# A change to a kernel

A Trainium2 kernel in raw Bass. Each change is traced through the code before it is run; then its result is given, and at the end why.

## The inputs

From the reference program:

~~~python
D_MODEL = 1024
BATCH = 1
SEQ = 256
DEPTH = 2
PLE_DIM = 256
DIFF_HEADS = 8
DIFF_HEAD_DIM = 64
DIFF_V_DIM = 2 * DIFF_HEAD_DIM
MLA_HEADS = 8
MLA_Q_RANK = 384
MLA_KV_RANK = 256
MLA_NOPE_DIM = 64
MLA_ROPE_DIM = 32
MLA_V_DIM = 64
ROPE_THETA = 10000.0
REL_BUCKETS = 32
REL_MAX_DIST = 128
DENSE_FF = 2816
N_EXPERTS = 8
TOP_K = 2
EXPERT_FF = 3584
EXPERT_BLOCK = 128
Q_BLOCK = 128
EPS = 1e-5
DEEPNORM_ALPHA = (2.0 * DEPTH) ** 0.25
DEEPNORM_BETA = (8.0 * DEPTH) ** -0.25
N_DENSE = (DEPTH + 1) // 2
N_MOE = DEPTH // 2
DIFF_Q_COLS = DIFF_HEADS * 2 * DIFF_HEAD_DIM
DIFF_K_COLS = DIFF_HEADS * 2 * DIFF_HEAD_DIM
DIFF_V_COLS = DIFF_HEADS * DIFF_V_DIM
GATE_COLS = 2 * D_MODEL
IN_SIZES = (DIFF_Q_COLS, DIFF_K_COLS, DIFF_V_COLS, MLA_Q_RANK, MLA_KV_RANK, MLA_ROPE_DIM, GATE_COLS)
IN_SPLIT_IDX = [sum(IN_SIZES[:j + 1]) for j in range(len(IN_SIZES) - 1)]
IN_COLS = sum(IN_SIZES)
GRID_W = 64
EPS_2 = 1e-6
A_HEADS = 8
A_KV_HEADS = 2
A_HEAD_DIM = 64
A_BLOCK = 128
def setup_inputs(seed=0):
    out = dict(first_inputs(seed))
    for name, value in second_inputs(seed + 1).items():
        if name != "x":
            out[name + "_2"] = value
    return out
def setup_inputs(seed=0):
    import zlib
    import numpy as np
    out = dict(_drawn_inputs(seed))
    spreads = {}
    factors = {'b_gate': 4.847,
     'diff_subln_g': 3.43,
     'mla_q_norm_g': 4.995,
     'mla_kv_norm_g': 7.088,
     'q_norm_g_2': 8.0,
     'k_norm_g_2': 8.0}
    for name, (base, spread) in spreads.items():
        noise = np.random.default_rng([zlib.crc32(name.encode()), seed]).standard_normal(out[name].shape)
        drawn = base * np.exp(spread * noise) if base else spread * noise
        out[name] = jnp.asarray(drawn.astype(out[name].dtype))
    for name, factor in factors.items():
        out[name] = (out[name] * factor).astype(out[name].dtype)
    return out
~~~

## The kernel

This version passes the check below. Parts that the changes do not touch are left out, as marked.

~~~python
import math
from contextlib import ExitStack
from dataclasses import dataclass
import concourse.bass as bass
from concourse import mybir
from concourse.alu_op_type import AluOpType as ALU
F32 = mybir.dt.float32
F32R = mybir.dt.float32r
I32 = mybir.dt.int32
I16 = mybir.dt.int16
ACT = mybir.ActivationFunctionType
AX = mybir.AxisListType
# ... lines 13 to 41 left out
    def up(self, name, *keys, by=1):
        if name not in self.sems:
            self.sems[name] = self.new(name)
        self.n[name] = self.n.get(name, 0) + by
        for key in keys:
            self.found[key] = (self.sems[name], self.n[name])
        return self.sems[name], by
    def at(self, *key):
        if self.known is None:
            return None, 0
        return self.known[key]
    def counted(self):
        self.known, self.found, self.n = self.found, {}, {}
class Memory:
# ... lines 56 to 77 left out
    def first(self, t, hl, c):
# ... lines 79 to 120 left out
        with ExitStack() as c0:
# ... lines 122 to 124 left out
            with ExitStack() as c1:
                self.hT = hl("hT", [128, 22, 256], c1)
                self.tmp, self.sgm = t("tmp", [128, 1024], F32, c1), t("sgm", [128, 1024], F32, c1)
# ... lines 128 to 142 left out
        with ExitStack() as c0:
            self.gate, self.mask = t("gate", [128, 2, 8], F32, c0), t("mask", [128, 2, 8], F32, c0)
            self.pos, self.cnt = t("pos", [128, 2, 8], F32, c0), t("cnt", [1, 8], I32, c0)
            with ExitStack() as c1:
                self.fg1, self.fb1 = t("fg", [128, 1024], F32, c1), t("fb", [128, 1024], F32, c1)
            self.xs, self.iota = hl("xs", [128, 2, 1024], c0), t("iota", [128, 256], I16, c0)
            self.sel, self.selg = t("sel", [128, 2, 256], F32R, c0), t("selg", [128, 2, 256], F32, c0)
            self.selgT = t("selgT", [128, 2, 256], F32, c0)
            with ExitStack() as c1:
                self.pf1, self.pTe1, self.gE1, self.gP1 = self.ple(t, hl, c1)
                self.lgt, self.rv = t("lgt", [128, 2, 8], F32, c1), t("rv", [128, 8], F32, c1)
                self.ky, self.oh = t("ky", [128, 2, 8], F32, c1), t("oh", [128, 2, 2, 8], F32, c1)
                self.mm, self.kx = t("mm", [128, 2, 2], F32, c1), t("kx", [128, 2], F32, c1)
                self.g12, self.tri = t("g12", [128, 3, 2], F32, c1), t("tri", [128, 2, 128], F32, c1)
            self.hTe, self.hb = hl("hTe", [128, 28, 256], c0), t("hb", [128, 2, 2, 512], F32, c0)
    def second(self, t, hl, c):
        with ExitStack() as c0:
            self.gm, self.odn = t("gm", [128, 4, 2, 512], F32, c0), t("odn", [128, 2, 8, 64], F32, c0)
            with ExitStack() as c1:
                self.bd = t("bd", [128, 2, 32], F32, c1)
                self.qkv = t("qkv", [128, 3, 2, 512], F32, c1)
                self.mk, self.ng = t("mk", [128, 18, 64], F32, c1), t("ng", [128, 64], F32, c1)
                with ExitStack() as c2:
                    self.grid(t, hl, c2)
                with ExitStack() as c2:
                    self.delta(t, c2)
            self.md, self.obT3 = t("md", [128, 2, 1024], F32, c0), hl("obT2", [128, 4, 256], c0)
            self.mT2 = hl("mT2", [128, 8, 256], c0)
        self.hT2 = hl("hT2", [128, 22, 256], c)
        self.cwf, self.sgf = t("cwf", [128, 44, 3], F32, c), t("sgf", [128, 4, 256], F32, c)
        self.ci = [t("ci0", [128, 4, 258], F32, c)]
        with ExitStack() as c0:
            self.gn, self.hrm = t("gn", [128, 1024], F32, c0), t("hrm", [128, 2, 1024], F32, c0)
        self.ci += [t("ci1", [128, 4, 258], F32, c)]
        self.co = [[t(f"co{k}{n}", [128, 4, 256], F32, c) for k in range(2)] for n in range(2)]
    def grid(self, t, hl, c):
        self.ob2 = t("ob2", [128, 2, 512], F32, c)
        self.sqd = t("sqd", [128, 16, 64], F32, c)
        self.sgd = self.sqd[:, :, :].rearrange("p (c k) n -> p c (k n)", c=4)
        with ExitStack() as c1:
            self.qk, self.sqa = t("qka", [128, 2, 10, 64], F32, c1), t("sqa", [128, 4, 320], F32, c1)
            self.gr, self.gg = t("gr", [128, 2, 2, 32], F32, c1), t("gga", [128, 2, 64], F32, c1)
# ... lines 185 to 191 stand in the diff
            self.sg_, self.pT2 = t("sg_", [128, 2, 2, 512], F32, c1), t("pT2", [128, 2, 2, 512], F32, c1)
            self.mxg, self.smg = t("mxg", [128, 2, 4], F32, c1), t("smg", [128, 2, 4], F32, c1)
        self.oaT2 = hl("oaT2", [128, 4, 256], c)
    def delta(self, t, c):
        two = lambda name, shape: [t(f"{name}{d}", shape, F32, c) for d in range(2)]
        self.dsm, self.gt = t("sm4", [128, 4, 2, 16], F32, c), t("gt", [128, 2, 2, 8], F32, c)
        self.S = [t(f"S{k}", [128, 2, 4, 64], F32, c) for k in range(2)]
        self.u, self.dwT, self.qdT = two("u", [128, 512]), two("wT", [128, 4, 128]), two("qdT", [128, 4, 128])
        self.R, self.W, self.Q = two("R", [128, 8, 128]), two("W", [128, 2, 512]), two("Q", [128, 512])
        self.E = [r[:, 0:4, :].rearrange("p a b -> p (a b)") for r in self.R]
        self.A = [[self.gm[:, 1, d, :] for d in range(2)], two("A", [128, 512])]
        self.qkT = [[t(f"qkT{tt}{d}", [128, 512], F32, c) for d in range(2)] for tt in range(2)]
        self.kd = two("kd", [128, 512])
        self.zs = t("zs", [128, 2, 512], F32, c)
class Gemm:
    def __init__(self, stage, x, W, form, kt, n0, w, needs=()):
        self.stage, self.x, self.form, self.kt, self.n0, self.w, self.needs = stage, x, form, kt, n0, w, needs
        self.split = self.fresh = self.early = None
        if form == "b":
            self.units = [(W, 0, kt, n0 + c, min(256, w - c)) for c in range(0, w, 256)]
        else:
            self.units = [(W, k, min(4, kt - k), n0, w) for k in range(0, kt, 4)]
class Plan:
    def __init__(self, a, m, lead=True):
        self.a, self.m, self.slot, self.gemms, self.order = a, m, {}, {}, []
        for i in range(2):
            self.mixer(i)
            self.ffn(i)
        for l in range(2):
            self.mixer2(l)
            self.ffn2(l)
        self.units, self.unit, self.end = [], {}, []
        held = set(JOINT.values())
        for step in self.order:
            late = step[0] in ("ln", "rms", "out") and step[1] in held
            if step[0] == "u":
                self.unit[step[1:]] = len(self.units)
                self.units.append(self.gemms[step[1]].units[step[2]])
                late = step[1] in JOINT and step[2] == len(self.gemms[step[1]].units) - 1
            self.end.append(len(self.units) + (step[0] == "soon") - late - AHEAD * (step[0] == "embed"))
# ... lines 232 to 235 left out
    def mixer(self, i):
# ... lines 237 to 240 left out
        for nm, n0 in (("q", 0), ("k", 1024)):
            for cb in range(2):
                job += self.gemm((nm, i, cb), "qkv", m.xT, W, "b", 8, n0 + 512 * cb, 512, xt)
        for cb in range(2):
            job += self.gemm(("v", i, cb), "qkv", m.xT, W, "a", 8, 2048 + 512 * cb, 512, xt)
# ... lines 246 to 312 left out
    def ffn(self, i):
# ... lines 314 to 316 left out
        for cb in range(2):
            if i == 0:
                pg.append(self.gemm(("pg", i, cb), "ple", m.xT, a["w_ple_gate"][i], "a", 8, 512 * cb, 512, xt))
# ... lines 320 to 359 left out
    def mixer2(self, l):
# ... lines 361 to 365 left out
        for j in range(3):
            din.append(self.gemm(("dc", l, j), "conv", m.xT, W, "b", 8, 768 + 512 * j, 512, xt))
# ... lines 368 to 375 left out
        tap = lambda j, *k: [("tap", l, j, k_) for k_ in k]
# ... lines 377 to 382 left out
        o += [u[4], ("gT", l), u[5], gs[0], gs[1]] + tap(0, 0, 1) + [u[6], gt[0]] + tap(0, 2, 3)
        o += [u[7], gp[0]] + tap(0, 4) + [("sig", l, 0), gs[2], ("silu", l, 0), u[8], gt[1], ("ctr", l, 0)] + tap(1, 0, 1)
        o += [u[9], gp[1], gs[3]] + tap(1, 2, 3) + [u[10], u[11], gt[2]] + tap(1, 4) + [("sig", l, 1)] + tap(2, 0) + [("silu", l, 1)] + tap(2, 1)
        o += [u[12], ("ctr", l, 1), gp[2], gt[3], ("qks", l)] + tap(2, 2)
        o += [u[13], gp[3]] + tap(2, 3, 4) + [("sig", l, 2), ("silu", l, 2), ("qkn", l), zb[1][0], ("obT2", l), ("ctr", l, 2), zb[1][1]]
# ... lines 388 to 442 left out
        self.at = k.counts.at
        self.prev, self.next_unit, self.tiles = None, 0, 2
    def up(self, name, *keys):
        sem, by = self.c.up(name, *keys)
        self.prev = (sem, self.c.n[name])
        return sem, by
# ... lines 449 to 495 left out
        self.prev, self.next_unit = state
class Tensor(Engine):
# ... lines 498 to 521 left out
    def do(self, step):
        what, a = step[0], step[1:]
        if what == "u":
            self.unit(*a)
        elif what == "embed":
            self.e.wait_ge(*self.at("ld", "ident"))
            for t in range(2):
                self.normed("x0", t)
        elif what == "tables":
            ps = self.fill(("step",), ("dt",))
            self.e.wait_ge(*self.at("ld", "tb"))
            self.e.wait_ge(*self.at("ld", "step"))
# ... lines 534 to 575 left out
        elif what == "pT":
            self.e.wait_ge(*self.at("ld", "pf", a[0]))
# ... lines 578 to 588 left out
        elif what == "ctr":
            self.conv_turn(*a)
        elif what == "gT":
            self.e.wait_ge(*self.at("grope", a[0], 1))
# ... lines 593 to 602 left out
        elif what in ("dd", "de", "kq", "gram", "qkT", "t0", "lq", "lu", "du", "s1", "s2"):
# ... lines 604 to 735 left out
    def normed(self, tag, t):
        if tag[0] == "n" or tag[0:2] == "f2":
            self.tile("ln", self.m.hrm, tag, t, ("rms", tag, t, 0), ("rms", tag, t, 1))
        elif tag != "f1":
            self.tile("ln", self.m.x, tag, t, *([("ld", "x", t)] * 2 if tag == "x0" else [("ln", tag, t, c) for c in range(2)]))
# ... lines 741 to 748 left out
    def awake(self, ps, n):
        wide = self.m.ident[:, :].unsqueeze(1).broadcast_to([128, 4, 128])
        for k in range(n):
            self.e.matmul(ps[:, 0:512], self.m.ident[:, :], wide, start=True, stop=True)
# ... lines 753 to 873 left out
    def count_tokens(self):
# ... lines 875 to 877 left out
        e.wait_ge(*self.at("ld", "tri"))
# ... lines 879 to 924 left out
    def conv_turn(self, l, j):
        e, m = self.e, self.m
        key = ("ctr", l, j)
        ps = self.fill(key, key)
        e.wait_ge(*self.at("cv", l, j))
        for q in range(2):
            for k in range(4):
                ins = e.transpose(ps[:, q * 512 + k * 128:q * 512 + k * 128 + 128], m.cv[j][:, k, q * 128:q * 128 + 128],
# ... lines 933 to 973 left out
        if what in ("dd", "de", "kq", "gram", "qkT"):
# ... lines 975 to 979 left out
    def delta_front(self, what, l, t=0, d=0):
        e, m = self.e, self.m
        key = (what, l, t, d) if what in ("de", "qkT") else (what, l, t) if what != "dd" else (what, l)
        if what == "dd":
            e.wait_ge(*self.at("ld", "mk", l))
# ... lines 985 to 994 left out
            for c in range(2):
                ins = e.matmul(v(ALL, 512 * c + 64), m.mk[64 * c:64 * c + 64, 2, 0:1].broadcast_to([64, 128]), g(c),
# ... lines 997 to 1003 left out
        elif what == "kq":
# ... lines 1005 to 1007 left out
            for j in range(2):
                for r_ in range(4):
                    ins = e.transpose(ps[:, j * 512 + r_ * 128:j * 512 + r_ * 128 + 128],
                                      m.qkv[:, 1 - j, t, r_ * 128:r_ * 128 + 128], m.ident[:, :])
# ... lines 1012 to 1091 left out
        first, S = step == 0 and n == 0, m.S[n % 2]
# ... lines 1093 to 1159 left out
class Scalar(Engine):
# ... lines 1161 to 1178 left out
    def do(self, step):
        e, m, what, a = self.e, self.m, step[0], step[1:]
# ... lines 1181 to 1187 left out
        elif what == "tables":
            e.activation(m.pick[:, :, :], m.ident[:, :].unsqueeze(2).broadcast_to([128, 128, 32]), ACT.Copy) \
# ... lines 1190 to 1231 left out
        elif what == "gates":
            c = slice(2 * a[1], 2 * a[1] + 2)
            e.wait_ge(*self.at("ev", "g", a[0], 2 * a[1] + 1))
            e.activation(m.g[:, c], m.g[:, c], ACT.Sigmoid).then_inc(*self.up("a_gate", ("gate",) + a))
# ... lines 1236 to 1239 left out
        elif what == "mT":
            self.high("merge", ("mT",) + a, bands(self.psum("mT", *a), 4), m.mT[0][:, 4 * a[1]:4 * a[1] + 4, :])
        elif what == "ln":
            self.layernorm(a[0])
        elif what == "pT":
            dst = m.pTe if a[0] == 0 else m.pTe1
            self.high("ple", ("pT",) + a, bands(self.psum("pT", *a), 4)[:, 0:2, :], dst[0][:, :, :])
        elif what == "route":
            e.wait_ge(*self.at("g12"))
            e.activation(m.g12[:, 0, :], m.g12[:, 0, :], ACT.Exp).then_inc(*self.up("a_route", ("gexp",)))
        elif what == "rows":
            for t in range(2):
                e.wait_ge(*self.at("ln", "m1", t))
            e.activation(m.xs[0][:, :, :], m.x[:, :, :], ACT.Copy).then_inc(*self.up("a_route", ("xsh",)))
        elif what == "counts":
            e.wait_ge(*self.at("cnt"))
            self.count = [e.value_load(m.cnt[0:1, ex:ex + 1], min_val=0, max_val=256) for ex in range(8)]
        elif what == "gather":
            for d0 in (0, 4):
                key = ("xg", a[0], 0, d0)
                e.wait_ge(*self.at("full", *key))
                e.activation(m.xT[0][:, d0:d0 + 4, :], bands(self.psum(*key), 4), ACT.Copy) \
                    .then_inc(*self.up("a_moe", key))
        elif what == "turn":
            e.wait_ge(*self.at("full", "turn", a[0]))
            e.activation(m.selgT[:, :, :], bands(self.psum("turn", a[0]), 4)[:, 0:2, :], ACT.Copy) \
                .then_inc(*self.up("a_moe", ("selgT", a[0])))
        elif what == "across":
            ex, cb = a
            n = 128 * self.tiles
            e.wait_ge(*self.at("full", "ac", ex, cb))
            e.activation(m.hTe[0][:, 4 * cb:4 * cb + 4, 0:n], bands(self.psum("ac", ex, cb), 4)[:, :, 0:n], ACT.Copy) \
                .then_inc(*self.up("a_moe", ("hiT", "hTe", ex, cb)))
        elif what == "rms":
            self.rms(a[0])
        elif what == "sig":
            e.wait_ge(*self.at("tap", *a))
            e.activation(m.sgd, m.cv[a[1]][:, :, :], ACT.Sigmoid).then_inc(*self.up("a_conv", ("tsg",) + a))
        elif what == "ctr":
            e.wait_ge(*self.at("full", "ctr", *a))
            e.activation(m.qkv[:, a[1]], bands(self.psum("ctr", *a)), ACT.Copy).then_inc(*self.up("a_conv", ("ctr",) + a))
        elif what == "gn":
            self.root((("gn8", "gn2")[a[2]],) + a[0:2])
        elif what == "gT":
            for nm, dst, n, scale in (("gTq", m.qT2, 4, 0.125), ("gTk", m.kT2, 2, 1.0)):
                e.wait_ge(*self.at("full", nm, *a))
                e.activation(dst[:, :, :], bands(self.psum(nm, *a), 4)[:, 0:n, :], ACT.Copy, scale=scale) \
                    .then_inc(*self.up("a_grid", (nm,) + a))
        elif what == "gs":
            self.soft("grid", m.sg_, m.mxg, m.smg, a[1] % 2, ((0, 0, 256), (1, 256, 256)), ("gmx",) + a, ("gexp",) + a,
                      bands(self.psum("gs", *a)))
        elif what == "gt":
            e.wait_ge(*self.at("full", "gt", *a))
            e.activation(m.pT2[:, a[1] % 2, :, :], bands(self.psum("gt", *a)), ACT.Copy) \
                .then_inc(*self.up("a_grid", ("gt",) + a))
        elif what == "obT2":
            self.high("grid", ("obT2",) + a, bands(self.psum("obT2", *a), 4), m.oaT2[0][:, :, :])
        elif what == "qkn":
            self.root(("qk", a[0]))
        elif what in ("dd", "de", "kq", "qkT", "t0", "lq", "du", "s2"):
            self.delta(what, *a)
        elif what == "zsig":
            e.wait_ge(*self.at("ev", "zb", *a, 1))
            e.activation(m.zs[:, :, :], m.odn[:, :, :, :].rearrange("p t h n -> p t (h n)"), ACT.Sigmoid) \
                .then_inc(*self.up("a_delta", ("zsg",) + a))
        elif what == "dend":
            self.root(("out", a[0]))
        elif what == "odT":
            e.wait_ge(*self.at("full", "odT", *a))
            for y, b, q in MIXED:
                e.activation(blocks_of(m.obT3[0])[:, :, q], mixed(self.psum("odT", *a))[:, :, y, b], ACT.Copy) \
                    .then_inc(*self.up("hi_merge2", ("hiT", "odT", y) + a))
        elif what == "mdT":
            self.high("merge2", ("mdT",) + a, bands(self.psum("mdT", *a), 4), m.mT2[0][:, 4 * a[1]:4 * a[1] + 4, :])
        elif what == "fend":
# ... lines 1315 to 1317 left out
    def product(self, g, G):
        e, m, nm = self.e, self.m, g[0]
        if nm in ("bo", "bd", "wo", "w2", "w3", "e3", "oat", "od", "wo2", "dn"):
            if nm == "w3":
                cb, n = g[1], G.w // 128
                e.wait_ge(*self.at("ev", "w3", cb))
                e.activation(m.hT[0][:, 4 * cb:4 * cb + n, :],
                             m.tmp[:, 0:2 * G.w].rearrange("p (k n) -> p k n", n=256), ACT.Copy) \
# ... lines 1326 to 1337 left out
        elif nm in ("cq", "ck"):
# ... lines 1339 to 1350 left out
        elif nm == "w1":
            if g[1]:
                e.wait_ge(*self.at("ev", "w3", g[1] - 1))
            e.activation(m.sgm[:, 0:2 * G.w], ps[:, 0:2 * G.w], ACT.Sigmoid).then_inc(*self.up("a_ffn", ("sgm", g[1])))
# ... lines 1355 to 1357 left out
        elif nm == "pg":
            if g[2]:
                e.wait_ge(*self.at("py", g[1], 0))
            e.activation(m.gE[:, :, :], bands(ps), ACT.Sigmoid).then_inc(*self.up("a_ple", ("ev",) + g))
        elif nm == "pr":
# ... lines 1363 to 1367 left out
            e.activation(m.gE1[:, :, o:THIRD], bands(ps)[:, :, o:THIRD], ACT.Sigmoid).then_inc(*self.up("a_ple", ("ev",) + g))
        elif nm == "e1":
# ... lines 1370 to 1374 left out
            e.activation(m.hb[:, cb % 2, 0:self.tiles, :], bands(ps)[:, 0:self.tiles, :], ACT.Sigmoid) \
# ... lines 1376 to 1379 left out
        elif nm == "dc":
            if g[2] == 2:
                e.wait_ge(*self.at("tap", g[1], 0))
            e.activation(m.cin[g[2] % 2][:, :, 2:258], bands(ps, 4), ACT.Copy).then_inc(*self.up("a_conv", ("ev",) + g))
        elif nm == "zb":
# ... lines 1385 to 1390 left out
            ins.then_inc(*self.up("a_conv", ("ev",) + g))
            if k == 0:
                self.beta(g)
        elif nm == "gm":
            e.activation(m.gm[:, (g[2] + 2) % 4], bands(ps), ACT.Sigmoid).then_inc(*self.up("a_gate2", ("ev",) + g))
# ... lines 1396 to 1402 left out
        elif nm == "up":
            _, l, cb, k = g
            n = G.w // 128
            if (cb, k) == (0, 0):
                e.wait_ge(*self.at("ld", "cwf", l))
# ... lines 1408 to 1420 left out
    def convolved(self, l, cb, k):
        e, m, co = self.e, self.m, self.m.co[cb % 2]
        n = min(512, 2816 - 512 * cb) // 128
        if k == 0:
# ... lines 1425 to 1427 left out
            e.activation(m.sgf[:, 0:n, :], co[0][:, 0:n, :], ACT.Sigmoid).then_inc(*self.up("a_ffn2", ("fsg", l, cb)))
# ... lines 1429 to 1432 left out
    def beta(self, g):
        e, m, l = self.e, self.m, g[1]
        e.wait_ge(*self.at("ld", "al1", l))
        e.wait_ge(*self.at("ld", "al0", l))
# ... lines 1437 to 1442 left out
        e.activation(m.bd[:, :, 0:16], m.bd[:, :, 0:16], ACT.Sigmoid).then_inc(*self.up("a_beta", ("beta", l)))
# ... lines 1444 to 1448 left out
    def soft(self, stage, s, mx, sm, b, parts, ready, key, src=None):
        src = s[:, b] if src is None else src
# ... lines 1451 to 1546 left out
    def copy(self, full, key, dst, o, n, parts=0):
        src = self.psum(*full)[:, o:o + n]
# ... lines 1549 to 1551 left out
class Vector(Engine):
# ... lines 1553 to 1563 left out
    def rsqrt(self, key, dst, src, scale, eps, post=1.0):
# ... lines 1565 to 1572 left out
    def do(self, step):
        e, m, what, a = self.e, self.m, step[0], step[1:]
# ... lines 1575 to 1600 left out
        elif what == "ms":
            b = a[1] % 2
            mb = m.cmask[:, :].unsqueeze(1).broadcast_to([128, 2, 384])
# ... lines 1604 to 1646 left out
            self.route()
        elif what == "count":
            self.count_tokens()
        elif what == "counts":
            self.gated(1)
            self.select(0)
        elif what == "select":
            self.select(a[0])
        elif what == "gather":
            if a[0] == 0:
                self.gated(2)
            for d0 in (0, 4):
                key = ("xg", a[0], 1, d0)
                e.wait_ge(*self.at("full", *key))
                e.tensor_copy(m.xT[1][:, d0:d0 + 4, :], bands(self.psum(*key), 4)).then_inc(*self.up("d_moe", key))
            if a[0] == 0:
                self.counts()
        elif what == "across":
            ex, cb = a
            n = 128 * self.tiles
            self.low("moe", ("hTe", ex, cb), bands(self.psum("ac", ex, cb), 4)[:, :, 0:n], m.hTe,
                     (ALL, slice(4 * cb, 4 * cb + 4), slice(0, n)))
        elif what == "scatter" and a != (7, 1):
            yy = m.y1[:, :, 512 * a[1]:512 * a[1] + 512]
            e.wait_ge(*self.prev)
            e.wait_ge(*self.at("full", "sc", *a))
            e.tensor_tensor(yy, yy, bands(self.psum("sc", *a)), ALU.add).then_inc(*self.up("d_moe", ("y",) + a))
        elif what == "rms":
            self.rms(a[0])
        elif what == "out":
            for t in range(2):
                self.add_tile(("dn", 1, 1), t)
        elif what == "cstart":
            for k in range(2):
                e.memset(m.cin[k][:, :, 0:2], 0.0)
# ... lines 1682 to 1688 stand in the diff
            e.tensor_tensor(cv, cv, m.sgd, ALU.mult).then_inc(*self.up("d_conv", ("cv",) + a))
        elif what == "gn":
            self.grid_norm(*a)
        elif what == "gr":
            self.grid_rope(*a)
        elif what == "gs":
            b = a[1] % 2
            e.wait_ge(*self.at("full", "gs", *a))
            ps = bands(self.psum("gs", *a))
            for q in range(2):
                ins = e.tensor_reduce(m.mxg[:, b, q::2], ps[:, :, 256 * q:256 * q + 256], AX.X, ALU.max, negate=True)
            ins.then_inc(*self.up("d_grid", ("gmx",) + a))
        elif what == "gt":
            b = a[1] % 2
            e.wait_ge(*self.at("gexp", *a))
            e.reciprocal(m.smg[:, b, :], m.smg[:, b, :]).then_inc(*self.up("d_grid"))
        elif what == "gp":
            self.heads_out("grid", ("gp",) + a, m.smg, m.ob2, ("ob2",) + a)
        elif what == "obT2":
            self.low("grid", ("obT2",) + a, bands(self.psum("obT2", *a), 4), m.oaT2, (ALL, ALL, ALL))
        elif what == "qks":
            e.wait_ge(*self.at("ctr", a[0], 1))
            for j in range(2):
                x3 = m.qkv[:, j].rearrange("p t (h n) -> p (t h) n", n=64)
                e.wait_ge(*self.prev)
                e.tensor_tensor(m.sqd[:, :, :], x3, x3, ALU.mult).then_inc(*self.up("d_grid"))
                e.wait_ge(*self.prev)
                e.reduce_sum(m.rs[:, 16 * j:16 * j + 16], m.sqd[:, :, :], AX.X).then_inc(*self.up("d_grid"))
            e.wait_ge(*self.prev)
            for j, scale in ((0, 64.0), (1, 1.0)):
                r = m.rs[:, 16 * j:16 * j + 16]
                ins = e.tensor_scalar(r, r, scale, scale * 1e-6, ALU.mult, ALU.add)
            ins.then_inc(*self.up("d_root", ("rs", "qk", a[0])))
        elif what == "qkn":
            e.wait_ge(*self.at("sqrt", "qk", a[0]))
            e.reciprocal(m.rs[:, 0:32], m.rs[:, 0:32]).then_inc(*self.up("d_root"))
            e.wait_ge(*self.prev)
            for j in range(2):
                x3 = m.qkv[:, j].rearrange("p t (h n) -> p (t h) n", n=64)
                ins = e.tensor_tensor(x3, x3, m.rs[:, 16 * j:16 * j + 16].unsqueeze(2).broadcast_to([128, 16, 64]), ALU.mult)
            ins.then_inc(*self.up("d_grid", ("qkn", a[0])))
        elif what in ("dd", "de", "gram", "M0", "lu", "dr", "du"):
            self.delta(what, *a)
        elif what in ("s1", "s2"):
# ... lines 1733 to 1753 left out
    def tables(self):
        e, m = self.e, self.m
        e.wait_ge(*self.at("ld", "pq"))
        e.wait_ge(*self.at("ld", "pk"))
# ... lines 1758 to 1774 left out
        e.wait_ge(*self.at("ld", "own"))
        e.wait_ge(*self.at("ld", "cmask"))
        e.wait_ge(*self.at("full", "step"))
        e.tensor_tensor(m.dtf[:, :, :], self.psum("step")[:, 0:8].unsqueeze(1).broadcast_to([128, 4, 8]),
                        m.own[:, 0:4].unsqueeze(2).broadcast_to([128, 4, 8]), ALU.mult).then_inc(*self.up("d_table"))
# ... lines 1780 to 1784 left out
    def put_bias(self, i):
        e, m, ps = self.e, self.m, self.psum("far", i)
        e.wait_ge(*self.at("full", "bias", i))
        if i < 8:
# ... lines 1789 to 1791 left out
            mask = m.cmask[:, :].rearrange("p (a n) -> p a n", a=3)[:, 0:3:2, k].unsqueeze(1).broadcast_to([128, 8, 2, 16])
        else:
# ... lines 1794 to 1796 left out
            mask = m.cmask[:, k].unsqueeze(1).broadcast_to([128, 8, 32])
# ... lines 1798 to 1800 left out
    def angles(self):
        e, m = self.e, self.m
        e.wait_ge(*self.at("ld", "invf"))
# ... lines 1804 to 1816 left out
        src = m.ang
# ... lines 1818 to 1834 left out
    def latent_norm(self, i):
        e, m = self.e, self.m
        e.wait_ge(*self.at("ev", "ck", i))
        for nm, dst, n, g, gn, o in (("cq", m.cq, 384, m.gq, "gq", 0), ("ck", m.ck, 256, m.gk, "gk", 2)):
# ... lines 1839 to 1844 left out
            e.wait_ge(*self.at("ld", gn, i))
# ... lines 1846 to 1849 left out
    def rope(self, i):
# ... lines 1851 to 1855 left out
        for t in range(2):
            for src, nh in ((q4[:, t, :, 64:96], 8), (m.ck[:, t, 256:288].unsqueeze(1), 1)):
                cs = m.cos[:, t, :].unsqueeze(1).broadcast_to([128, nh, 16])
                sn = m.sin[:, t, :].unsqueeze(1).broadcast_to([128, nh, 16])
# ... lines 1860 to 1869 left out
            e.tensor_copy(m.kk[:, t, :, 64:96], m.ck[:, t, 256:288].unsqueeze(1).broadcast_to([128, 8, 32])) \
# ... lines 1871 to 1876 left out
    def heads_out(self, stage, full, sm, ob, key):
# ... lines 1878 to 1881 left out
        for q in range(2):
            po = bands(self.psum(*full))[:, :, (1 - q) * 64:(1 - q) * 64 + 64]
            oo = ob[:, 1 - q, 128 * hp:128 * hp + 128].rearrange("p (m n) -> p m n", m=2)
            rb = sm[:, b, q::2].unsqueeze(2).broadcast_to([128, 2, 64])
            ins = e.tensor_tensor(oo, po, rb, ALU.mult)
        ins.then_inc(*self.up("d_" + stage, key))
    def products_of_lambda(self, i):
        e, m = self.e, self.m
        for k in range(4):
            e.wait_ge(*self.at("ld", "lq", i, k))
# ... lines 1892 to 1902 left out
    def diff_scores(self, i, h):
# ... lines 1904 to 1906 left out
        bb = m.bias[:, h, :].unsqueeze(1).broadcast_to([128, 2, 384])
# ... lines 1908 to 1926 left out
    def diff_norm(self, i):
# ... lines 1928 to 1937 left out
        e.tensor_tensor(o16, o16, r.unsqueeze(2).broadcast_to([128, 16, 128]), ALU.mult).then_inc(*self.up("d_diff"))
        e.wait_ge(*self.prev)
        e.wait_ge(*self.at("ld", "sg", i))
        e.tensor_tensor(o16, o16, m.sg[:, :].unsqueeze(1).broadcast_to([128, 16, 128]), ALU.mult) \
            .then_inc(*self.up("d_diff", ("dnorm", i)))
    def layernorm(self, tag):
# ... lines 1944 to 1950 left out
        for t in range(2):
# ... lines 1952 to 1964 left out
            if t == 0:
                e.wait_ge(*self.at("ld", gn, i))
                e.wait_ge(*self.at("ld", bn, i))
# ... lines 1968 to 2001 left out
    def product(self, g, G):
# ... lines 2003 to 2005 left out
        if nm in ("q", "k", "v", "cq", "ck", "uq", "ukv", "pp", "pr", "e2", "dc", "gm", "qa", "ka"):
# ... lines 2007 to 2020 left out
        if nm == "g":
            for t in range(2):
                e.wait_ge(*self.at("ld", "g", *g[1:], t))
# ... lines 2024 to 2028 left out
        elif nm in ("bd", "od"):
# ... lines 2030 to 2046 left out
        elif nm in ("wo2", "dn"):
# ... lines 2048 to 2053 left out
        elif nm == "w3":
# ... lines 2055 to 2059 left out
            e.tensor_tensor(m.tmp[:, 0:n], ps[:, 0:n], m.sgm[:, 0:n], ALU.mult).then_inc(*self.up("d_ffn", ("ev",) + g))
            self.low("ffn", ("hT", cb), m.tmp[:, 0:n].rearrange("p (k n) -> p k n", n=256), m.hT,
# ... lines 2062 to 2099 left out
    def rank(self):
        e, m = self.e, self.m
        e.wait_ge(*self.at("logits"))
        e.wait_ge(*self.at("ld", "rv"))
        rb = m.rv[:, :].unsqueeze(1).broadcast_to([128, 2, 8])
        wide = lambda x_: x_.unsqueeze(2).broadcast_to([128, 2, 8])
        for s in range(2):
            e.tensor_reduce(m.mm[:, s, :], m.lgt[:, :, :], AX.X, ALU.max).then_inc(*self.up("d_route"))
            e.wait_ge(*self.prev)
            e.tensor_tensor(m.ky[:, :, :], m.lgt[:, :, :], wide(m.mm[:, s, :]), ALU.is_equal).then_inc(*self.up("d_route"))
# ... lines 2110 to 2114 left out
            e.tensor_tensor(m.oh[:, s, :, :], rb, wide(m.kx[:, :]), ALU.is_equal).then_inc(*self.up("d_route"))
# ... lines 2116 to 2124 left out
    def route(self):
        e, m = self.e, self.m
        wide = lambda x_: x_.unsqueeze(2).broadcast_to([128, 2, 8])
# ... lines 2128 to 2134 left out
        for s in range(2):
            ins = e.tensor_tensor(m.oh[:, s, :, :], m.oh[:, s, :, :], wide(m.g12[:, 1 + s, :]), ALU.mult)
# ... lines 2137 to 2153 left out
    def select(self, ex):
        e, m = self.e, self.m
        if ex == 0:
            e.wait_ge(*self.prev)
            e.wait_ge(*self.at("ld", "iota"))
# ... lines 2159 to 2176 left out
            if tag != "n0" or t:
                self.rms_tile(tag, t)
        self.tile_low(tag, 1)
        if tag != "n0":
            self.more()
    def rms_tile(self, tag, t):
        e, m, r = self.e, self.m, self.m.rs[:, 12 + t:13 + t]
        e.wait_ge(*self.at("sq", tag, t))
        e.scalar_tensor_tensor(r, m.rs[:, 8 + 2 * t:9 + 2 * t], 1e-6, m.rs[:, 9 + 2 * t:10 + 2 * t], ALU.add, ALU.add) \
            .then_inc(*self.up("d_root", ("rs", "rms", tag, t)))
        e.wait_ge(*self.at("sqrt", "rms", tag, t))
        e.reciprocal(r, r).then_inc(*self.up("d_root"))
        e.wait_ge(*self.prev)
        if t == 0:
            e.wait_ge(*self.at("ld", "gn", tag))
        for c in range(2):
            k = slice(512 * c, 512 * c + 512)
            e.scalar_tensor_tensor(m.hrm[:, t, k], m.x[:, t, k], r, m.gn[:, k], ALU.mult, ALU.mult) \
                .then_inc(*self.up("d_ln", ("rms", tag, t, c), ("rms", tag, t)))
    def head_norm(self, sem, key, x3, n, g, sq, o, scale, post, done, first=()):
        e, m = self.e, self.m
        r = m.rs[:, o:o + n]
        e.tensor_tensor(sq, x3, x3, ALU.mult).then_inc(*self.up(sem, *first))
        e.wait_ge(*self.prev)
        e.reduce_sum(r, sq, AX.X).then_inc(*self.up(sem))
        self.rsqrt(key, r, r, scale, 1e-6, post=post)
        e.wait_ge(*self.prev)
        e.tensor_tensor(x3, x3, r.unsqueeze(2).broadcast_to([128, n, 64]), ALU.mult).then_inc(*self.up(sem, done))
        if g is not None:
            e.wait_ge(*self.prev)
            e.tensor_tensor(x3, x3, g.unsqueeze(1).broadcast_to([128, n, 64]), ALU.mult).then_inc(*self.up(sem, done))
    def tap(self, l, j, k):
        e, m, cin, cv = self.e, self.m, self.m.cin[j % 2], self.m.cv[j]
        if k == 0:
            if j == 0:
# ... lines 2212 to 2218 stand in the diff
        for c in range(4):
            wc = m.cw[:, 4 * j + c, k:k + 1]
            if k == 0:
                ins = e.tensor_scalar(cv[:, c, :], cin[:, c, 0:256], wc, None, ALU.mult)
            else:
                ins = e.scalar_tensor_tensor(cv[:, c, :], cin[:, c, k:k + 256], wc, cv[:, c, :], ALU.mult, ALU.add)
        ins.then_inc(*self.up("d_conv", ("tapped", l, j, k), ("tap", l, j)))
    def grid_norm(self, l, t, gi):
        e, m = self.e, self.m
        o, n = (0, 8) if gi == 0 else (8, 2)
        s3 = m.sqa[:, 0:2, :].rearrange("p a b -> p (a b)").rearrange("p (h n) -> p h n", n=64)[:, 0:n, :]
        e.wait_ge(*self.at("ev", "ka", l))
        e.wait_ge(*self.prev)
        if t == 0:
            e.wait_ge(*self.at("ld", "gg", l, gi))
        self.head_norm("d_grid", (("gn8", "gn2")[gi], l, t), m.qk[:, t, o:o + n, :], n, m.gg[:, gi, :], s3, 0, 1.0 / 64, 1.0,
                       ("gnd", l, t, gi))
    def grid_rope(self, l, t):
        e, m = self.e, self.m
        e.wait_ge(*self.prev)
        x5 = m.qk[:, t].rearrange("p h (a s n) -> p h a s n", a=2, s=2)
        x1, x2 = x5[:, :, :, 0, :], x5[:, :, :, 1, :]
        tb = lambda k: m.gr[:, t, k, :].rearrange("p (a n) -> p a n", a=2).unsqueeze(1).broadcast_to([128, 10, 2, 16])
        cs, sn = tb(0), tb(1)
        r = [m.sqa[:, k, :].rearrange("p (h a n) -> p h a n", h=10, a=2) for k in range(4)]
        if t == 0:
            e.wait_ge(*self.at("ld", "gr", l))
        e.tensor_tensor(r[0], x1, cs, ALU.mult)
        e.tensor_tensor(r[1], x2, sn, ALU.mult)
        e.tensor_tensor(r[2], x1, sn, ALU.mult)
        e.tensor_tensor(r[3], x2, cs, ALU.mult).then_inc(*self.up("d_grid"))
        e.wait_ge(*self.prev)
        e.tensor_tensor(x1, r[0], r[1], ALU.subtract)
        e.tensor_tensor(x2, r[3], r[2], ALU.add).then_inc(*self.up("d_grid"))
        e.wait_ge(*self.prev)
        e.tensor_copy(m.kk2[:, t], m.qk[:, t, 8:10, :].unsqueeze(2).broadcast_to([128, 2, 2, 64])) \
            .then_inc(*self.up("d_grid", ("grope", l, t)))
    def beta(self, g):
        e, m, l = self.e, self.m, g[1]
        dl = m.bd[:, :, 16:32]
        dtb = m.al[:, 1, :].unsqueeze(1).broadcast_to([128, 2, 16])
        alb = m.al[:, 0, :].unsqueeze(1).broadcast_to([128, 2, 16])
        e.wait_ge(*self.at("bdv", l))
        e.wait_ge(*self.at("ld", "al1", l))
# ... lines 2263 to 2273 left out
    def delta(self, what, *a):
        e, m, K = self.e, self.m, a[-3:]
        l, d = a[0], a[-1]
        wide = lambda x_, n=64: x_.unsqueeze(2).broadcast_to([128, 8, n])
        heads = lambda x_: x_.rearrange("p (h n) -> p h n", h=8)
        mask = lambda k: m.mk[:, k, :].unsqueeze(1).broadcast_to([128, 8, 64])
# ... lines 2280 to 2294 left out
        elif what == "de":
# ... lines 2296 to 2299 left out
            e.tensor_tensor(heads(m.E[d]), heads(self.psum("de", *a)[:, 0:512]), wide(sm(0, t, d)), ALU.subtract) \
# ... lines 2301 to 2323 left out
        elif what == "dr":
            t = K[1] ^ d
            kh, vh = (heads(m.qkv[:, j, t, :]) for j in (1, 2))
            e.wait_ge(*self.at("full", "lq", 5, *K))
            e.tensor_tensor(m.R[d][:, :, 0:64], vh, wide(m.bd[:, t, 8 * d:8 * d + 8]), ALU.mult)
            e.tensor_tensor(m.R[d][:, :, 64:128], kh, wide(sm(3, t, d)), ALU.mult).then_inc(*self.up("d_delta", ("R",) + K))
        else:
            for d in range(2):
                t, K = a[1] ^ d, a + (d,)
                e.wait_ge(*self.at("full", "lu", 5, *K))
                e.tensor_tensor(heads(m.Q[d][:, :]), heads(m.qkv[:, 0, t, :]), wide(sm(1, t, d)), ALU.mult) \
                    .then_inc(*self.up("d_delta", ("qf",) + K))
    def delta_scan(self, what, l, step, n):
# ... lines 2337 to 2339 left out
        before = (l, step, 0) if n else (l, 0, 1)
        if what == "s1":
# ... lines 2342 to 2352 left out
            for d in range(2):
                g = m.gt[:, n ^ d, step ^ d, 4 * d:4 * d + 4].unsqueeze(2).broadcast_to([128, 4, 64])
# ... lines 2355 to 2383 left out
    def convolve(self, l, cb, k):
# ... lines 2385 to 2387 left out
        if (cb, k) == (0, 0):
            e.wait_ge(*self.at("ld", "cwf", l))
        e.wait_ge(*self.at("tap0", l, cb, k))
        for tap in (1, 2):
            if tap == 2:
                e.wait_ge(*self.prev)
            for c in range(n):
                wc = m.cwf[:, 22 * k + 4 * cb + c, tap:tap + 1]
                ins = e.scalar_tensor_tensor(co[k][:, c, :], ci[:, c, tap:tap + 256], wc, co[k][:, c, :], ALU.mult, ALU.add)
# ... lines 2397 to 2407 left out
class Pool(Engine):
# ... lines 2409 to 2411 left out
    def load(self, key, dst, src):
# ... lines 2413 to 2416 left out
        self.e.dma_start(dst, src).then_inc(*self.c.up(name, ("ld",) + key, by=16))
        self.landed.append((self.c.sems[name], self.c.n[name]))
    def rows(self, key, dst, src, n):
        self.load(key, dst, src.broadcast_to([128, n]))
# ... lines 2421 to 2431 left out
    def do(self, step):
        e, m, w, what, a = self.e, self.m, self.a, step[0], step[1:]
# ... lines 2434 to 2457 left out
            e.wait_ge(*self.at("full", "mT", i, 1))
            self.load(("pf", i), (m.pf if i == 0 else m.pf1)[:, :, :], w["p"][i].rearrange("a (t p) d -> p (a t) d", p=128))
            if i == 0:
                self.rows(("fg", 0), m.fg[:, :], w["ln_ffn_g"][0:1, :], 1024)
                self.rows(("fb", 0), m.fb[:, :], w["ln_ffn_b"][0:1, :], 1024)
            else:
                self.rows(("rv",), m.rv[:, :], w["c_rev"], 8)
                self.load(("tri",), m.tri[:, :, :], w["c_tri"])
                self.rows(("iota",), m.iota[:, :], w["c_iota"], 256)
        elif what == "ln" and a[0] == "f0":
            e.wait_ge(*self.at("ln", "f0", 1))
            self.latent_rows(1)
        elif what == "gains":
            for half in range(2):
                e.wait_ge(*self.at("xg", 7, half, 4))
            self.rows(("fg", 1), m.fg1[:, :], w["ln_ffn_g"][1:2, :], 1024)
            self.rows(("fb", 1), m.fb1[:, :], w["ln_ffn_b"][1:2, :], 1024)
        elif what == "rms" and a[0] == "n0":
            e.wait_ge(*self.at("full", "e2", 7, 1))
            self.rows(("gn", "n0"), m.gn[:, :], w["norm_mix_g_2"][0:1, :], 1024)
        elif what == "mdT" and a[1] == 1:
            l = a[0]
            e.wait_ge(*self.at("md", *a))
            self.rows(("gn", f"f2{l}"), m.gn[:, :], w["norm_ffn_g_2"][l:l + 1, :], 1024)
        elif what == "fend" and a[0] == 0:
            e.wait_ge(*self.at("hT2", 0, 5))
            self.rows(("gn", "n1"), m.gn[:, :], w["norm_mix_g_2"][1:2, :], 1024)
        elif what == "cstart":
            l = a[0]
            e.wait_ge(*self.at("xT", f"n{l}", 1))
            self.load(("cw", l), m.cw[:, :, :], w["dn_conv_w_2"][l])
            self.load(("gr", l), m.gr[:, :, :, :], w["c_grid"])
            self.rows(("gg", l, 0), m.gg[:, 0, :], w["q_norm_g_2"][l:l + 1, :], 64)
            self.rows(("gg", l, 1), m.gg[:, 1, :], w["k_norm_g_2"][l:l + 1, :], 64)
            self.rows(("al0", l), m.al[:, 0, :], w["dn_a_log_2"][l].rearrange("(x d) h -> x (d h)", x=1), 16)
# ... lines 2493 to 2498 stand in the diff
            e.wait_ge(*self.at("ld", "mk", l))
            e.wait_ge(*self.at("full", "gp", l, 3))
            e.wait_ge(*self.at("full", "ctr", l, 2))
            for t in range(2):
                for d in range(2):
                    e.tensor_tensor(self.spread(t, d).rearrange("p (h n) -> p h n", h=8),
                                    m.bd[:, t, 16 + 8 * d:24 + 8 * d].unsqueeze(2).broadcast_to([128, 8, 64]),
                                    m.mk[:, 1 - d, :].unsqueeze(1).broadcast_to([128, 8, 64]), ALU.mult) \
                        .then_inc(*self.up("p_delta", ("spread", l, t, d)))
        elif what == "zsig":
            zs, zr = m.zs[:, :, :], m.odn[:, :, :, :].rearrange("p t h n -> p t (h n)")
            e.wait_ge(*self.at("zsg", *a))
            e.tensor_tensor(zs, zs, zr, ALU.mult).then_inc(*self.up("p_delta", ("zr",) + a))
        elif what == "zn":
            l = a[0]
            zs = m.zs[:, :, :].rearrange("p t (h n) -> p (t h) n", n=64)
            e.wait_ge(*self.at("zr", l))
            e.wait_ge(*self.at("ld", "ng", l))
            e.tensor_tensor(zs, zs, m.ng[:, :].unsqueeze(1).broadcast_to([128, 16, 64]), ALU.mult) \
                .then_inc(*self.up("p_delta", ("zn", l)))
        elif what == "gram":
            for d in range(2):
                self.delta_decayed(*a, d)
        elif what == "M0":
            self.delta_mask(0, *a)
        elif what == "lq":
            self.delta_mask(*a)
        elif what == "kd":
            l, step, d = a
            t = step ^ d
            heads = lambda x_: x_.rearrange("p (h n) -> p h n", h=8)
            e.wait_ge(*(self.at("full", "o", l, 0, 1) if step else self.at("full", "t0", l, 0, d)))
            e.tensor_tensor(heads(m.kd[d][:, :]), heads(m.qkv[:, 1, t, :]),
                            m.dsm[:, 2, t, 8 * d:8 * d + 8].unsqueeze(2).broadcast_to([128, 8, 64]), ALU.mult) \
                .then_inc(*self.up("p_delta", ("kd",) + a))
        elif what == "fstart":
# ... lines 2535 to 2540 stand in the diff
        self.rows(("gk", i), m.gk[:, :], w["mla_kv_norm_g"][i:i + 1, :], 256)
    def delta_decayed(self, l, t, d):
        e, m = self.e, self.m
        heads = lambda x_: x_.rearrange("p (h n) -> p h n", h=8)
        e.wait_ge(*self.at("A0", l, t, d))
        e.tensor_tensor(heads(m.A[t][d][:, :]), heads(m.A[t][d][:, :]),
                        m.bd[:, t, 8 * d:8 * d + 8].unsqueeze(2).broadcast_to([128, 8, 64]), ALU.mult) \
            .then_inc(*self.up("p_delta", ("Ab", l, t, d)))
    def delta_mask(self, k, l, step, d):
        e, m, K = self.e, self.m, (l, step, d)
        t = step ^ d
        heads = lambda x_: x_.rearrange("p (h n) -> p h n", h=8)
        if k > 1:
            e.wait_ge(*self.at("full", "lq", k - 1, *K))
        elif k == 0:
            e.wait_ge(*(self.at("E", 5, l, 0, d) if step else self.at("Ab", l, t, d)))
        elif step:
            e.wait_ge(*self.at("full", "dT", l, 0, d))
        else:
            e.wait_ge(*self.at("Q0", l, 1, d))
            e.wait_ge(*self.at("Ab", l, 1, d))
        e.tensor_tensor(heads(m.E[d] if k else self.first_inverse(K)), heads(m.A[t][d][:, :]),
                        m.mk[:, 4 + 6 * d + k, :].unsqueeze(1).broadcast_to([128, 8, 64]), ALU.mult) \
            .then_inc(*self.up("p_delta", (("E", k) if k else ("M0",)) + K))
class Sync(Engine):
    def __init__(self, k, e):
        super().__init__(k, e)
        self.out = k.out
    def run(self):
        e, m, p = self.e, self.m, self.p
        e.dma_start(m.ident[:, :], self.a["c_ident"]).then_inc(*self.c.up("ident", ("ld", "ident"), by=16))
        for t in range(2):
            e.dma_start(m.x[:, t, :], self.a["x"][0, t * 128:t * 128 + 128, :]).then_inc(*self.c.up(f"x{t}", ("ld", "x", t), by=16))
        o = 0
# ... lines 2575 to 2631 left out
def constants():
# ... lines 2633 to 2645 left out
    for low in (True, False):
        for k in range(6):
# ... lines 2648 to 2650 left out
            ms.append(blk & (up % (2 * b) >= b) & (dn % (2 * b) < b))
# ... lines 2652 to 2688 left out
~~~

## The check

Each version is built for the chip and then run in the instruction-level simulator with its race detector on. The run must end, and the outputs must be finite and agree with the reference within bounds. A version can fail by a data race, a semaphore race, a deadlock, NaN or inf, wrong values, a read of memory that it has not written, or a refusal by the build. The simulator fills memory that was never written with NaN and refuses most reads of bytes that still belong to an earlier tile.

## Change 1, to the kernel above

~~~diff
--- before.py
+++ after.py
@@ -185,7 +185,7 @@
             self.va = t("va", [128, 2, 2, 64], F32, c1)
             self.cw, self.cin = t("cw", [128, 12, 5], F32, c1), [t(f"cin{k}", [128, 4, 260], F32, c1) for k in range(2)]
             self.cv = [t("cv", [128, 4, 256], F32, c1)] * 2
-            self.cv.append(self.cin[1][:, :, 2:258])
+            self.cv.append(self.qkv[:, 2].rearrange("p t (a n) -> p (t a) n", n=256))
             self.al, self.sp = t("al", [128, 2, 16], F32, c1), t("sp", [128, 2, 16], F32, c1)
             self.kk2 = t("kk2", [128, 2, 2, 2, 64], F32, c1)
             self.qT2, self.kT2 = t("qT2", [128, 4, 256], F32, c1), t("kT2", [128, 2, 256], F32, c1)
@@ -1682,7 +1682,8 @@
                 ins = e.memset(m.cin[k][:, :, 258:260], 0.0)
             ins.then_inc(*self.up("d_conv", ("edges", a[0])))
         elif what == "tap":
-            self.tap(*a)
+            if a[1] < 2:
+                self.tap(*a)
         elif what == "silu":
             e.wait_ge(*self.at("tsg", *a))
             cv = m.cv[a[1]][:, :, :]
@@ -2212,7 +2213,7 @@
                 e.wait_ge(*self.at("ld", "cw", l))
                 e.wait_ge(*self.at("edges", l))
             else:
-                e.wait_ge(*(self.at("full", "ctr", l, 0) if j == 1 else self.at("tapped", l, 1, 4)))
+                e.wait_ge(*self.at("full", "ctr", l, 0))
             e.wait_ge(*self.at("ev", "dc", l, j))
         else:
             e.wait_ge(*self.at("tapped", l, j, k - 1))
@@ -2493,6 +2494,9 @@
             self.rows(("al1", l), m.al[:, 1, :], w["dn_dt_bias_2"][l].rearrange("(x d) h -> x (d h)", x=1), 16)
             self.load(("mk", l), m.mk[:, :, :], w["c_dn"])
             self.rows(("ng", l), m.ng[:, :], w["dn_out_norm_g_2"][l:l + 1, :], 64)
+        elif what == "tap":
+            if a[1] == 2:
+                self.taps_of_values(a[0], a[2])
         elif what == "dd":
             l = a[0]
             e.wait_ge(*self.at("beta", l))
@@ -2535,6 +2539,21 @@
             l = a[0]
             e.wait_ge(*self.at("xT", f"f2{l}", 1))
             self.load(("cwf", l), m.cwf[:, :, :], w["ffn_conv_w_2"][l])
+    def taps_of_values(self, l, k):
+        e, m, cv = self.e, self.m, self.m.cv[2]
+        src, tmp = m.cin[0][:, :, k:k + 256], m.sqa[:, :, 0:256]
+        wide = m.cw[:, 8:12, k:k + 1].broadcast_to([128, 4, 256])
+        if k == 0:
+            e.wait_ge(*self.at("ld", "cw", l))
+            e.wait_ge(*self.at("edges", l))
+            e.wait_ge(*self.at("ev", "dc", l, 2))
+            e.wait_ge(*self.at("grope", l, 1))
+            e.tensor_tensor(cv, src, wide, ALU.mult).then_inc(*self.up("p_conv", ("tapped", l, 2, 0)))
+        else:
+            e.wait_ge(*self.at("tapped", l, 2, k - 1))
+            e.tensor_tensor(tmp, src, wide, ALU.mult).then_inc(*self.up("p_conv"))
+            e.wait_ge(*self.prev)
+            e.tensor_tensor(cv, cv, tmp, ALU.add).then_inc(*self.up("p_conv", ("tapped", l, 2, k), ("tap", l, 2)))
     def latent_rows(self, i):
         m, w = self.m, self.a
         self.rows(("gq", i), m.gq[:, :], w["mla_q_norm_g"][i:i + 1, :], 384)
~~~

### Trace

1. The diff, hunk by hunk.
- Line 185: `cv[2]` moves from a view of `cin[1]` to `qkv[:, 2]` seen as [128, 4, 256].
- Line 1682: Vector runs `tap` only for j below 2.
- Line 2212: Vector's branch for j=2 goes, with its wait on `("tapped", l, 1, 4)`.
- Line 2493: Pool takes the j=2 taps.
- Line 2535: `taps_of_values` reads `cin[0]` and `cw[:, 8:12]`, uses `sqa[:, :, 0:256]` as temporary, writes `cv[2]` and increments the new semaphore `p_conv`.

2. Shapes of the new view. `qkv` is [128, 3, 2, 512], so `qkv[:, 2]` is [128, 2, 512]. Splitting 512 into 2 x 256 and merging gives [128, 4, 256], 1024 fp32 per partition. `conv_turn` reads `m.cv[2][:, k, q*128:q*128+128]` for k 0..3 and q 0..1, inside that range. The ACT `ctr` step then overwrites `m.qkv[:, 2]`. Can it overwrite before PE has read? It waits on `("full", "ctr", l, 2)`, which follows all eight transposes, and the Trainium skill's PSUM page says matmuls complete in program order. This closes.

3. Operands on Pool. `cin[0]`, `cw`, `sqa` and `qkv` are all SBUF; no PSUM is touched, which GpSimd could not reach. `cw[:, 8:12, k:k+1]` is [128, 4, 1] broadcast to [128, 4, 256]; rows 4*2+c for c 0..3 are 8..11, the same as Vector used. The source at k=4 is `cin[0][:, :, 4:260]`, ending exactly at the width 260. `tmp` takes 256 of 320 columns. All are legal.

4. Order inside the Pool taps. k=0: waits on `cw`, edges, `dc` 2 and `grope` 1, then cv = src*w0. k=1: waits on `tapped` 0, writes tmp, waits on `prev`, adds into cv. At k=4 the last add registers `("tapped", l, 2, 4)` and `("tap", l, 2)`. Per layer `p_conv` rises by 1 + 4*2 = 9. Tmp at k=2 waits on `tapped` 1, so the earlier add has read it. Only Pool increments `p_conv`. `sqa` was last used by `grid_rope`, whose r reads precede the `grope` copy behind a wait on `prev`, so the temporary is free.

5. Old contents of `cin[0]` and `qkv[:, 2]`. ACT writes `cin[0]` for `dc` 2 after `("tap", l, 0)`, so the j=0 taps have read it. The reader of `qkv[:, 2]` from layer 0 is `dr` (`for j in (1, 2)`), whose results lead into layer 0's output and so ahead of layer 1's `xT`, on which layer 1's convolution rests. No conflict appears there.

6. Now the ordering lost with Vector's taps. Step order from the plan:
`[u[12], ("ctr", l, 1), gp[2], gt[3], ("qks", l)] + tap(2, 2)`, then `[u[13], gp[3]] + tap(2, 3, 4) + [("sig", l, 2), ("silu", l, 2), ("qkn", l)`.
ACT's `sig` does `e.wait_ge(*self.at("tap", *a))` and writes `m.sgd`. That is `self.sqd[:, :, :].rearrange(...)`, the same bytes as `sqd`, 16*64 = 1024 fp32. Who else uses these bytes between `sig` 1 and `sig` 2?

7. First, `silu` 1 reads `sgd` on Vector. Could ACT's `sig` 2 overwrite it early? ACT performs `ctr` 1 before `sig` 2; that waits on PE's `full`, and PE waits on `("cv", l, 1)`, which `silu` 1 increments. Closed by that chain.

8. Second, `qks` on Vector. For j=0: `e.tensor_tensor(m.sqd[:, :, :], x3, x3, ALU.mult)`, a wait on `prev`, then `e.reduce_sum(m.rs[...], m.sqd[:, :, :], AX.X)`; the same again for j=1. It starts after `("ctr", l, 1)`, an ACT event. Formerly taps (2,2) to (2,4) stood behind it on Vector, and `qks` waits for its own last reduce before its scalar operations, so `("tap", l, 2)` implied that `qks` was finished with `sqd`. Now that key comes from Pool.

9. Does Pool wait on anything after `qks`? Its waits are `cw`, `edges`, ACT's `dc` 2, `grope` 1 and its own `p_conv`. `grope` 1 precedes `qks` in Vector's order, since `gT` waits on it before `u[5]`. None follows `qks`.

10. Does ACT meet anything after `qks` before `sig` 2? Its printed waits are `ctr` 1 (full), `gt` 3 (full) and the evacuation of `u[13]`. `qks` publishes `("rs", "qk", l)`; the step it serves, `qkn`, with ACT's root, comes after `sig` 2. A later Vector event is `gp[3]`, whose `ob2` feeds `obT2`, also after `sig` 2. A PSUM slot refilled for `u[12]` would wait on an earlier reader, which precedes `qks`. The lines of `fill` are left out, but `qks` itself reads no PSUM and frees no bank.

11. So `sig` 2 (ACT write of `sgd`) and `qks` (Vector write and read of `sqd`) have no edge between them. Pool's nine instructions can be slow enough to leave the values right in practice, but slowness is not an order: a GpSimd completion says nothing of Vector's queue beyond what Pool had waited for.

12. Remaining place: Vector's `silu` 2 waits on `tsg` 2, itself behind `tap` 2 from Pool, so its in-place write on `cv[2]` follows Pool's last add. After it, `conv_turn` waits on `cv` 2. No cycle appears: Pool's waits all point to earlier steps.

13. Weighing. Shapes, memory kinds and the Pool chain hold. The unordered pair on `sqd`/`sgd` exists in both layers on any schedule, since it is a missing edge. A race detector is expected to report it first; wrong values would need the overlap to occur in time. The forecast is a data race between ACT's `sig` 2 and Vector's `qks`.

Verdict before the run: it fails with a data race (chance of passing: 7 in 100).

### Result

The version failed with a data race.

~~~text
RaceCondition: Single-core race (core 0)
WRITE(sqd_136) without proper synchronization with prior op READ(sqd_136) which is DVE instruction #1376, but this WRITE is only synchronized with DVE instructions through #1368.
Prior Instruction I-10447 : DVE TensorReduce wait:S[d_grid]>=36 out=[dt.float32@rs_18_set+16:[[64, 128], [1, 16]]] in=[dt.float32@sqd_136_set:[[1024, 128], [64, 16], [1, 64]]] op=AluOpType.add axis=AxisListType.X  update:S[d_grid]++1
Current Instruction I-5397 : ACT Activation wait:S[p_conv]>=9 out=[dt.float32@sqd_136_set:[[1024, 128], [1, 1024]]] in=[dt.float32@qkv_132_set+2048:[[3072, 128], [1, 1024]], 0, 1, 0] func=ActivationFunctionType.Sigmoid  update:S[a_conv]++1
~~~

## Trying a fix

Steps 6 to 11 found it. DVE #1376 is the second `reduce_sum` of `qks`, reading `sqd` into `rs[:, 16:32]`; I-5397 is ACT's `sig` 2, waiting only for `p_conv` 9. The missing edge is the existing key `("rs", "qk", l)`, published behind that reduce.

~~~diff
--- before.py
+++ after.py
@@ -1274,4 +1274,6 @@
             self.rms(a[0])
         elif what == "sig":
+            if a[1] == 2:
+                e.wait_ge(*self.at("rs", "qk", a[0]))
             e.wait_ge(*self.at("tap", *a))
             e.activation(m.sgd, m.cv[a[1]][:, :, :], ACT.Sigmoid).then_inc(*self.up("a_conv", ("tsg",) + a))
~~~

The scalar operation that publishes the key waits for the second reduce, so both reads of `sqd` precede ACT's write in each layer. No cycle should arise: `qks` stands before `sig` 2 in the step order and needs only `ctr` 1, which ACT has already done. No space or count changes. The remaining risk is a second lost edge hidden by this one, around `sqa` or `qkv[:, 2]`; the printed waits appear to cover both. Chance of passing: 88 in 100.

The patched version passed the check.

The run confirms that the patched version passes, in both layers. It was not run on a chip. The patch cures the fault: `sig` 2 now waits for a key published behind both reduces of `qks`, and the taps stay on Pool. It gives up any overlap of `sig` 2 with `qks`, an order that the kernel before the change also had. The printed code shows no other waiter on `("tap", l, 2)` to mend.

## Why change 1 failed

The rule: a write needs an edge from the earlier read of the same bytes, whatever name they go by. The message applies it, and the overview page of the Trainium skill calls unsynced concurrent access to one memory a real hazard. Before the change, Vector's j=2 taps k=2 to k=4 stood behind `qks`, so `("tap", l, 2)` also said that `sqd` was free.

The fault could give wrong values on a chip too: bad norms if ACT's write lands before a reduce has read the squares, or squares multiplied into v if `qks` writes over the sigmoids before `silu` 2 reads them. It was not run there.

The trace in hindsight. The forecast was right. Step 8 decided it, with steps 6 and 9: the moved key no longer implied that `qks` was done. The 9 increments of step 4 match the message's wait, and the pair of step 11 is the pair named. Step 10 rested on the left-out `fill`; the message settles that doubt for the pair it names. It names a pair from the first layer only, so the race of step 13 in the second layer is likely but was not seen. The patched version passed with one wait added for both layers, so the check found no second fault behind the first.

To carry over. When work that publishes a key moves to another engine, list what its old queue position also ordered, here the scratch bytes that the key's waiter overwrites through another name.
